# A change to a kernel

A Trainium2 kernel in raw Bass. Each change is traced through the code before it is run; then its result is given, and at the end why.

## The inputs

From the reference program:

~~~python
D_MODEL = 1024
BATCH = 1
SEQ = 1024
DEPTH = 1
HEAD_DIM = 64
N_HEADS = 4
BRANCH_W = N_HEADS * HEAD_DIM
N_BRANCH = 4
Q_BLOCK = 128
CMP_BLOCK = 32
SEL_BLOCK = 64
SEL_TOPK = 16
NSA_WINDOW = 512
SWA_WINDOW = 128
SWA_KV_HEADS = 2
RET_CHUNK = 128
RMS_EPS = 1e-6
LN_EPS = 1e-5
NEG_INF = -1e30
TINY = 1e-30
FORCED_SCORE = 1e4
IN_WIDTHS = (
    BRANCH_W, 6 * HEAD_DIM, 3 * N_HEADS, BRANCH_W,
    BRANCH_W, SWA_KV_HEADS * HEAD_DIM, SWA_KV_HEADS * HEAD_DIM, BRANCH_W,
    BRANCH_W, BRANCH_W, BRANCH_W, BRANCH_W,
    BRANCH_W, BRANCH_W, BRANCH_W, BRANCH_W,
)
IN_W = sum(IN_WIDTHS)
IN_OFFSETS = tuple(int(v) for v in np.cumsum(IN_WIDTHS)[:-1])
D_MIX = D_MODEL
D_CONF = D_MIX // 4
D_ATT = D_MIX // 4
D_SC = D_MIX // 4
D_POOL = D_MIX - D_CONF - D_ATT - D_SC
N_ATT_HEADS = D_ATT // HEAD_DIM
CONF_KERNEL = 31
SC_KERNEL = 3
POOL_WINDOWS = (2, 4, 8, 16)
N_POOL_GROUPS = len(POOL_WINDOWS)
POOL_GROUP_DIM = D_POOL // N_POOL_GROUPS
D_FF = 4 * D_MODEL
def setup_inputs(seed=0):
    out = dict(first_inputs(seed))
    for name, value in second_inputs(seed + 1).items():
        if name != "x":
            out[name + "_2"] = value
    return out
def setup_inputs(seed=0):
    import zlib
    import numpy as np
    out = dict(_drawn_inputs(seed))
    spreads = {}
    factors = {'b_ada': 3.53,
     'norm_g': 3.641,
     'cmp_pos': 8.0,
     'sink': 200.0,
     'b_forget_2': 8.0,
     'conf_ln_g_2': 3.643,
     'conf_ln_b_2': 21.35,
     'pool_scale_2': 2.775,
     'g_ple_pre_2': 5.764}
    for name, (base, spread) in spreads.items():
        noise = np.random.default_rng([zlib.crc32(name.encode()), seed]).standard_normal(out[name].shape)
        drawn = base * np.exp(spread * noise) if base else spread * noise
        out[name] = jnp.asarray(drawn.astype(out[name].dtype))
    for name, factor in factors.items():
        out[name] = (out[name] * factor).astype(out[name].dtype)
    return out
~~~

## The kernel

This version passes the check below. Parts that the changes do not touch are left out, as marked.

~~~python
from contextlib import ExitStack
import numpy as np
import concourse.bass as bass
from concourse import mybir
ALU = mybir.AluOpType
ACT = mybir.ActivationFunctionType
F32 = mybir.dt.float32
F32R = mybir.dt.float32r
BF16 = mybir.dt.bfloat16
I32 = mybir.dt.int32
AX = mybir.AxisListType.X
P = 128
S = 1024
D = 1024
NC = D // P
NB = S // P
H = 4
DH = 64
BW = H * DH
HALF = 512
# ... lines 21 to 32 left out
NGATE = 3 * H
NEIGHTH = 8
UPS = FF // P // NEIGHTH
def list_blocks():
    blocks = []
    def proj(br):
# ... lines 39 to 63 left out
BLOCKS = list_blocks()
INDEX = {name: b for b, (_, name) in enumerate(BLOCKS)}
BLOCK_LEN = [{"F": 8 * P, "M": 10 * P, "D": 8 * P}[kind] for kind, _ in BLOCKS]
BLOCK_OFF = [P * int(v) for v in np.cumsum([0] + BLOCK_LEN)]
def dense_part_events(names):
    return [("dense", INDEX[n], part) for n in names for part in range(4)]
def spread(dense, steps):
    out, done = [], 0
    for n, ev in enumerate(dense):
        out.append(ev)
        want = (n + 1) * len(steps) // len(dense)
# ... lines 75 to 84 stand in the diff
        out += dense_part_events([br + name]) + late
        late = [("turn", br + name)] if name[0] in "vtg" else []
    return out + late
def list_timeline():
    def merge_names(br):
        return [br + "m%d" % n for n in range(NC)]
    def z_events(br):
# ... lines 92 to 98 stand in the diff
    tl += spread(dense_part_events(merge_names("D")), soft_events(U_SWA, NSWA))
    tl += proj_events("C")
    tl += z_events("B")
    tl += spread(dense_part_events(merge_names("B")), [("stick", s) for s in range(NSTICK + 3)])
    tl += proj_events("A")
    tl += z_events("C")
    tl += spread(dense_part_events(merge_names("C")),
                 [ev for s in range(5) for ev in (("cmp", s), ("pause",), ("pause",))]
                 + soft_events(U_SEL, NSEL + NWIN))
    tl += z_events("A")
    tl += dense_part_events(merge_names("A"))
    tl += [("split_merged",)]
    tl += dense_part_events("o%d" % n for n in range(NC))
    tl += [("norm2",)]
# ... lines 113 to 119 stand in the diff
    rest = ["cb0", "ca0", "cb1", "ca1", "sh0", "sc0", "sb0", "sh1", "sc1", "sb1", "p0", "p1"]
    tl += spread(dense_part_events("E" + n for n in rest), steps)
    tl += [("mix",)]
    tl += dense_part_events("x%d" % n for n in range(NC))
    tl += [("norm3",)]
    for e in range(NEIGHTH):
        tl += dense_part_events("u%d_%d" % (e, n) for n in range(UPS))
# ... lines 127 to 132 left out
def number_tiles():
    g, tiles = 0, {}
    for ev in TIMELINE:
# ... lines 136 to 145 left out
        elif ev[0] == "mix":
            tiles["yE0"] = g
            g += 2
    tiles["yE1"] = tiles["yE0"] + 1
    return tiles
TILE = number_tiles()
# ... lines 152 to 168 stand in the diff
def stick_q0(s):
    _, half, j = STICK[s]
    return max(0, j * P - half * HALF)
def table_layout():
    at, out = 0, {}
    for name, n in [("dist", S), ("ident", P), ("strict", P), ("tri", P), ("negones", P), ("ones", P),
# ... lines 175 to 180 left out
VECS = {}
# ... lines 182 to 191 left out
def build(nc, xT, pT, wstream, wada, vecs, tables, rtables, cw1, cw2, wpw, wpool, out):
    with ExitStack() as ctx:
        base = 16512
        K = 256
        def at(name, kib, shape, dt=F32):
            return nc.alloc_sbuf_tensor_at(name, shape, dt, offset=base + int(kib * 1024))
        def psum(name, shape):
            return ctx.enter_context(nc.psum_tensor(name, shape, F32))
        def sem(name):
            return ctx.enter_context(nc.semaphore(name))
        xhi = at("xhi", 0, [P, NC, S], F32R)
        xlo = at("xlo", 32, [P, NC, S], F32R)
        ada0 = at("ada0", 0, [P, 8, D])
        ada1 = at("ada1", 32, [P, 8, D])
        mm = at("mm", 64, [P, NC, S])
# ... lines 207 to 230 left out
        brq = at("brq", 161, [P, 2, S])
        brk = at("brk", 169, [P, 2, S])
        brv = at("brv", 177, [P, 2, NB, P])
        dq = at("dq", 64, [P, 2, S])
# ... lines 235 to 242 stand in the diff
        zs = [at("zs%d" % i, 186 + 4 * i, [P, S]) for i in range(2)]
# ... lines 244 to 249 stand in the diff
        top = 194 + (NTABLE * 4 + 31) // 32 * 32 / 1024
        small_at = [top]
        def small(name, shape, dt=F32):
# ... lines 253 to 260 left out
        csil = small("csil", [P, 8])
# ... lines 262 to 279 left out
        def t_(name, a=0, n=None):
            o, w = TABLES[name]
            return tab[:, o + a:o + (w if n is None else a + n)]
# ... lines 283 to 285 left out
        slot = [psum("slot%d" % i, [P, S]) for i in range(2)]
        ps4 = psum("ps4", [P, S])
        ps6 = psum("ps6", [P, HALF])
        ps7 = psum("ps7", [P, HALF])
        psb = [ps4[:, 0:HALF], ps4[:, HALF:S]]
# ... lines 291 to 297 stand in the diff
            sem(n) for n in ("x_lo2", "pq_done", "pq_used", "tq_done", "tq_added", "n2_t", "res_odd", "turned"))
        w_hi, w_lo, tile_done = sem("w_hi"), sem("w_lo"), sem("tile_done")
        slot_free = [sem("slot_free0"), sem("slot_free1")]
        x_hi, x_lo, x_src = sem("x_hi"), sem("x_lo"), sem("x_src")
        y_src, y_hi, y_lo = sem("y_src"), sem("y_hi"), sem("y_lo")
        u_src, u_hi, u_lo = sem("u_src"), sem("u_hi"), sem("u_lo")
        prod_done, sum_done = sem("prod_done"), sem("sum_done")
        csil_done, mod_mm, mod_done, masks_done = sem("csil_done"), sem("mod_mm"), sem("mod_done"), sem("masks_done")
        chunk_ready, sq_done, sq_added, nsum, nstd, nrstd = (
            sem(n) for n in ("chunk_ready", "sq_done", "sq_added", "nsum", "nstd", "nrstd"))
        dve_chain, act_chain, pool_chain = sem("dve_chain"), sem("act_chain"), sem("pool_chain")
        s_scores, s_biased, s_negmax, s_exp, s_pt, s_ptsb, s_out, s_norm, s_esk = (
            sem(n) for n in ("s_scores", "s_biased", "s_negmax", "s_exp", "s_pt", "s_ptsb", "s_out", "s_norm", "s_esk"))
        r_s, r_st, r_qx, r_state, r_o, r_y, r_sq, r_var, ret_done = (
            sem(n) for n in ("r_s", "r_st", "r_qx", "r_state", "r_o", "r_y", "r_sq", "r_var", "ret_done"))
        k_z, k_abs, k_log, k_sp, k_sum, k_r, k_a, k_mask, k_o, k_y = (
            sem(n) for n in ("k_z", "k_abs", "k_log", "k_sp", "k_sum", "k_r", "k_a", "k_mask", "k_o", "k_y"))
        c_pos, c_h, c_hs, c_kv, c_kvs, c_s, c_sb, c_e, c_p, c_t, c_tb, c_o, c_y = (
            sem("c_%s" % n) for n in ("pos", "h", "hs", "kv", "kvs", "s", "sb", "e", "p", "t", "tb", "o", "y"))
        f_x, f_abs, f_log, f_c, f_ct, f_ci, f_bc, f_cb = (
            sem("f_%s" % n) for n in ("x", "abs", "log", "c", "ct", "ci", "bc", "cb"))
        conf_done, m_mean, m_cent, m_sq, m_var, m_std, m_hat, m_silu, m_pw, m_pool, m_pool_in, sc_done, pl_in, pl_done = (
# ... lines 320 to 325 stand in the diff
        def wait_evacuated(eng, name, extra=0):
            g = TILE[name] + extra
            eng.wait_ge(slot_free[g % 2], g // 2 + 1)
# ... lines 329 to 339 left out
        def operand_version(name):
            if name[0] in "DBCA":
                return 0
            return {"o": 1, "E": 2, "x": 3, "u": 4, "g": 5}[name[0]]
        def flat(t):
            a = t[:]
            return a.rearrange("p a b -> p (a b)") if len(a.shape) == 3 else a
        dtab = rtab[:, 0:4 * P]
        xi = rtab[:, 4 * P:6 * P].rearrange("p (t q) -> p t q", t=2)
# ... lines 349 to 362 stand in the diff
                n = BLOCK_LEN[b]
                src = wstream[BLOCK_OFF[b]:BLOCK_OFF[b] + P * n].rearrange("(p n) -> p n", p=P)
                sp.dma_start(raw[:, 0:n], src).then_inc(raw_in, 16)
# ... lines 366 to 372 stand in the diff
                elif ev == ("cmp", 0):
                    sp.wait_ge(k_y, H)
                    sp.dma_start(cw1s[:], cw1).then_inc(cmp_in, 16)
                    sp.dma_start(cw2s[:], cw2).then_inc(cmp_in, 16)
                elif ev[0] == "split_merged":
                    for n in range(NC):
                        wait_split(sp, 1, n)
                        sp.dma_start(mm[:, n, :], xT[:, n, :]).then_inc(xres_in, 16)
                elif ev[0] == "norm2":
                    for n in range(NC):
                        sp.wait_ge(chunk_ready, n + 1)
                        sp.dma_start(res_dram[:, n, :], mm[:, n, :]).then_inc(res_out, 16)
                elif ev[0] == "mix":
                    sp.wait_ge(pl_done, 2)
                    sp.dma_start(wpws[:], wpw).then_inc(pw_in, 16)
                    sp.dma_start(wpls[:], wpool).then_inc(pw_in, 16)
                elif ev[0] == "dense" and ev[2] == 0 and BLOCKS[ev[1]][1] == "x1":
                    sp.wait_ge(res_out, 16 * NC)
                    wait_tile(sp, TILE["yE1"])
# ... lines 392 to 404 left out
        def _(pe):
            mm_ = nc.tensor.matmul
# ... lines 407 to 421 left out
            def dense(b, part):
# ... lines 423 to 486 left out
            def chunk_sums(k, j):
                if k:
                    pe.wait_ge(nstd, k)
                for n in range(NC):
                    pe.wait_ge(pq_done, 8 * j + n + 1)
                    for half in range(2):
                        o = mm_(psb[half], t_("ones"), sbuf[n % 2][:, half * HALF:(half + 1) * HALF],
                                start=n == 0, stop=n == 7)
                    if n < 7:
                        o.then_inc(pq_used, 1)
                o.then_inc(nsum, 1)
            def retention(n):
                if n < NB:
# ... lines 500 to 506 left out
                    for h in (0, 2, 1, 3):
                        if h == 1:
                            ordered(o)
                        r0 = DH * (h % 2)
# ... lines 511 to 514 left out
                    if n < NB - 1:
                        for h in range(H):
                            r0 = DH * (h % 2)
# ... lines 518 to 521 left out
                if n >= 1:
# ... lines 523 to 529 left out
                    for h in (0, 2, 1, 3):
                        if h == 1:
                            ordered(o)
                        r0 = DH * (h % 2)
# ... lines 534 to 549 left out
            def soft(u, first, count):
                m = u - 3
                if first <= m < first + count:
                    ph, h, i, lo, nb = unit(m)
# ... lines 554 to 571 left out
                if u < first + count:
                    ph, h, i, lo, nb = unit(u)
                    if u == first:
# ... lines 575 to 579 left out
                        elif ph == "SEL":
                            pe.wait_ge(c_y, 4)
                        elif ph == "FGT":
                            wait_evacuated(pe, "Ef")
                            wait_evacuated(pe, "Ek1")
# ... lines 585 to 597 stand in the diff
                            o = mm_(ps4[:, w - P:w], identb[:], upb[:], start=False, stop=True,
                                    skip_group_check=True)
                    o.then_inc(s_scores, 1)
                m = u - 2
                if first <= m < first + count and batches(m) > 1:
                    transposes(m, 1)
            def stick(s):
                if s < NSTICK:
                    h, half, j = STICK[s]
                    c0 = stick_q0(s)
                    r0 = DH * (h % 2)
                    if s == 0:
# ... lines 610 to 612 left out
                        pe.wait_ge(s_norm, NSWA)
# ... lines 614 to 618 left out
                if 2 <= s < NSTICK + 2:
                    m = s - 2
                    h, half, j = STICK[m]
                    c0 = stick_q0(m)
                    first = j == 4 * half + 3
# ... lines 624 to 631 left out
                if s >= 3:
                    m = s - 3
                    h, half, j = STICK[m]
                    c0 = stick_q0(m)
# ... lines 636 to 646 left out
            def compress(s):
# ... lines 648 to 661 left out
                elif s == 2:
# ... lines 663 to 665 left out
                    for h in (0, 2, 1, 3):
                        if h == 1:
                            ordered(o)
                        r0 = DH * (h % 2)
# ... lines 670 to 684 left out
                elif s == 4:
                    pe.wait_ge(c_tb, 2)
                    for h in range(H):
                        if h:
                            pe.wait_ge(c_y, h)
                        for i in (0, 4, 1, 5, 2, 6, 3, 7):
                            if 0 < i < 4:
                                ordered(o)
                            r0 = 32 * (i % 4)
# ... lines 694 to 697 left out
            def forget_prep(s):
                if s == 0:
                    pe.wait_ge(f_c, 1)
                    for tb in range(NB):
                        o = nc.tensor.transpose(ps7[:, tb * 4:tb * 4 + 4], ct[0:4, tb * P:(tb + 1) * P],
# ... lines 703 to 731 stand in the diff
                            pe.wait_ge(ret_done, 1)
                        elif ev[1] == "B":
                            pe.wait_ge(s_norm, NSWA)
                        elif ev[1] == "C":
                            pe.wait_ge(k_y, H)
                        else:
                            pe.wait_ge(s_norm, NSWA + NSEL + NWIN)
# ... lines 739 to 807 left out
        def _(act):
# ... lines 809 to 816 left out
            def square(k, j, n, src):
# ... lines 818 to 821 left out
                dst = pbuf[0] if n == 0 else sbuf[n % 2]
# ... lines 823 to 829 left out
            def std(k):
# ... lines 831 to 833 left out
                nc.scalar.activation(pbuf[1][:], ps4[:], ACT.Sqrt, bias=t_("eps6"), scale=1.0 / D).then_inc(nstd, 1)
            def evacuate(b):
                kind, name = BLOCKS[b]
                g = TILE[name]
                if name[0] in "DBCAE" and name[1] in "qk" and name[2:] in ("0", "1"):
# ... lines 839 to 841 left out
                    dst = ((dq if q else dk) if name[0] == "D" else (brq if q else brk))[:, t, :]
                    nc.scalar.activation(dst, slot[g % 2][:], ACT.Copy,
                                         scale=QSCALE if q else 1.0).then_inc(slot_free[g % 2], 1)
                elif name == "Acmp":
                    wait_tile(act, g)
                    nc.scalar.activation(acmp[:], slot[g % 2][:], ACT.Copy).then_inc(slot_free[g % 2], 1)
                elif name[0] in "DBCAE" and name[1] in "vtg":
                    br, t = name[0], int(name[2])
                    rows = NGATE if name[1] == "g" else P
                    wait_tile(act, g)
                    if name[1] == "t":
# ... lines 853 to 862 stand in the diff
                                         ACT.Sigmoid if name[1] == "g" else ACT.Copy).then_inc(slot_free[g % 2], 1)
                elif name[0] in "DBCA" and name[1] == "z":
                    r, t = BRANCHES.index(name[0]), int(name[2])
# ... lines 866 to 884 stand in the diff
                    square(1, 0, n, mm[:, n, :])
                    if n >= 3:
                        act.wait_ge(tq_added, n - 2)
                    nc.scalar.activation((acc2 if n == 0 else sqr2[n % 2])[:], mm[:, n, :], ACT.Square,
                                         scale=v_("final_g", n, 1)).then_inc(tq_done, 1)
                elif name == "Ef":
                    wait_tile(act, g)
                    nc.scalar.activation(ct[0:4, :], slot[g % 2][0:4, :], ACT.Identity, bias=v_("bf")[0:4, :]
                                         ).then_inc(slot_free[g % 2], 1)
# ... lines 894 to 943 left out
            def soft(u, first, count):
# ... lines 945 to 954 left out
                if u < first + count:
                    ph, h, i, lo, nb = unit(u)
# ... lines 957 to 964 left out
            def stick(s):
                if 2 <= s < NSTICK + 2:
                    m = s - 2
                    c0 = stick_q0(m)
# ... lines 969 to 972 left out
                if s < NSTICK:
                    c0 = stick_q0(s)
# ... lines 975 to 985 left out
            for ev in TIMELINE:
# ... lines 987 to 991 left out
                elif ev[0] == "ytrans":
                    br, n = ev[1], ev[2]
                    r = BRANCHES.index(br)
                    wait_evacuated(act, "y%s%d" % (br, n))
                    if r:
                        wait_tile(act, last_tile(INDEX[BRANCHES[r - 1] + "m7"]))
                    nc.scalar.activation(yhi[:, n, :], zs[n][:], ACT.Copy).then_inc(y_hi, 1)
                elif ev[0] == "retnorm":
                    act.wait_ge(r_var, 1)
                    nc.scalar.activation(st32[:, 2, :], st32[:, 1, :], ACT.Sqrt, bias=t_("eps5"),
                                         scale=1.0 / DH).then_inc(r_sq, 1)
                elif ev[0] == "soft":
                    if ev[2] == U_FGT and ev[1] < U_FGT + NFGT and unit(ev[1])[2] == 0:
# ... lines 1005 to 1011 stand in the diff
                    if ev[1] == 1:
                        act.wait_ge(c_h, 1)
# ... lines 1014 to 1018 left out
                        nc.scalar.activation(kct[:], ps6[:, 0:NCMP], ACT.Copy).then_inc(c_kvs, 1)
                        nc.scalar.activation(vc4[:], ps7[:, 0:DH], ACT.Copy).then_inc(c_kvs, 1)
# ... lines 1021 to 1098 left out
        def _(pool):
            tt = nc.gpsimd.tensor_tensor
# ... lines 1101 to 1125 left out
            def link(ins):
                chain[0] += 1
                ins.then_inc(pool_chain, 1)
                pool.wait_ge(pool_chain, chain[0])
            def window_sums(t):
# ... lines 1131 to 1137 left out
                src = v
                for step in range(1 + 2 * t + 1):
                    last = step == 2 * t + 1
                    sh = 1 << step
                    dst = zs[step % 2]
                    link(nc.gpsimd.tensor_copy(dst[:, 0:sh], src[:, 0:sh]))
                    ins = tt(dst[:, sh:S], src[:, sh:S], src[:, 0:S - sh], ALU.add)
                    if last:
                        ins.then_inc(pl_in, 1)
                    else:
                        link(ins)
                    src = dst
            split_weights(0)
            for ev in TIMELINE:
                if ev[0] == "dense":
                    kind, name = BLOCKS[ev[1]]
                    if ev[2] == 0 and ev[1] + 1 < nblocks:
                        split_weights(ev[1] + 1)
                    if ev[2] == 3:
# ... lines 1157 to 1163 stand in the diff
                            if n:
                                pool.wait_ge(tq_done, n + 1)
                                if n > 1:
                                    pool.wait_ge(tq_added, n - 1)
                                tt(acc2[:], acc2[:], sqr2[n % 2][:], ALU.add).then_inc(tq_added, 1)
                        elif name[0] == "x":
                            add_square(1, int(name[1]))
                        elif name[0] == "u":
                            e, n = (int(v) for v in name[1:].split("_"))
                            pool.wait_ge(u_hi, UPS * e + n + 1)
                            tt(ulo[:, n, :], tbuf[n % 2][:], uhi[:, n, :].bitcast(F32), ALU.subtract
                               ).then_inc(u_lo, 1)
                        elif name[0] == "g":
                            add_square(2, int(name[1]))
                        elif name in ("Ep0", "Ep1"):
                            window_sums(int(name[2]))
# ... lines 1180 to 1185 stand in the diff
                        pool.wait_ge(rtab_in, 16)
                        wait_evacuated(pool, "Dq0")
                        wait_evacuated(pool, "Dq1")
# ... lines 1189 to 1193 left out
                elif ev[0] == "stick":
                    m = ev[1] - 2
                    if 0 <= m < NSTICK and STICK_DIAG[m]:
                        c0 = stick_q0(m)
# ... lines 1198 to 1202 left out
                    if 0 <= m < NSTICK:
                        h, half, j = STICK[m]
                        c0 = stick_q0(m)
# ... lines 1206 to 1239 left out
        def _(dve):
            v = nc.vector
            chain = [0]
            def link(ins):
                chain[0] += 1
                ins.then_inc(dve_chain, 1)
                dve.wait_ge(dve_chain, chain[0])
# ... lines 1247 to 1252 left out
            def add_residual(k, j, post):
# ... lines 1254 to 1256 left out
                for n in range(NC):
                    scaled(mm[:, n, :], mm[:, n, :], v_(post, n, 1), t_ready)
                    if n % 2 == 0:
                        dve.wait_ge(t_ready, 8 * j + n + 1)
                        v.tensor_tensor(res[:, n, :], res[:, n, :], mm[:, n, :], ALU.add).then_inc(res_added, 1)
# ... lines 1262 to 1266 left out
            def copy_out(name, dst, extra=0):
                g = TILE[name] + extra
                wait_tile(dve, g)
                v.tensor_copy(dst, slot[g % 2][:]).then_inc(slot_free[g % 2], 1)
            def evacuate(b):
                kind, name = BLOCKS[b]
                g = TILE[name]
                if name[0] in "DBCA" and name[1] == "m":
# ... lines 1275 to 1282 stand in the diff
                    wait_tile(dve, g)
                    dve.wait_ge(xres_in, 16 * NC)
                    v.scalar_tensor_tensor(out=mm[:, n, :], in0=slot[g % 2][:], scalar=mod[:, 16 + n:17 + n],
                                           in1=mm[:, n, :], op0=ALU.mult, op1=ALU.add).then_inc(slot_free[g % 2], 1)
# ... lines 1287 to 1296 left out
                elif name in ("Eca0", "Eca1"):
# ... lines 1298 to 1300 left out
                    v.tensor_tensor(cu[:, t, :], slot[g % 2][:], zs[0][:], ALU.mult).then_inc(slot_free[g % 2], 1)
# ... lines 1302 to 1322 left out
                elif name in ("Ep0", "Ep1"):
# ... lines 1324 to 1326 left out
                    for r0, z in ((0, zs[0]), (DH, zs[1])):
# ... lines 1328 to 1332 left out
                        ins = v.tensor_tensor(ply[rr, t, 0:16], ply[rr, t, 0:16], vv[rr, 0:16], ALU.subtract)
# ... lines 1334 to 1423 left out
            def stick(s):
# ... lines 1425 to 1432 left out
                if 1 <= s <= NSTICK:
# ... lines 1434 to 1439 left out
                    if STICK_DIAG[m]:
                        link(ins)
                        ins = v.tensor_tensor(t[:, c0:c0 + P], t[:, c0:c0 + P], t_("strict"), ALU.mult)
# ... lines 1443 to 1450 left out
            def retention(n):
                if n < NB:
# ... lines 1453 to 1458 left out
                    if n < NB - 1:
                        for t in range(2):
                            u = ps6[:, t * DH:(t + 1) * DH]
                            if n == 0:
                                ins = v.tensor_copy(rst[:, 1, t, :], u)
                            else:
                                if t == 0:
                                    dve.wait_ge(r_state, n)
                                ins = v.scalar_tensor_tensor(out=rst[:, n + 1, t, :], in0=rst[:, n, t, :],
# ... lines 1468 to 1491 left out
            def compress(s):
# ... lines 1493 to 1497 left out
                elif s == 2:
# ... lines 1499 to 1508 left out
                    v.tensor_tensor(s3, s3, wide_(st32[:, 0, :]), ALU.add).then_inc(c_sb, 1)
# ... lines 1510 to 1516 left out
                elif s == 4:
                    wait_evacuated(dve, "turned Ag1")
                    wait_tile(dve, TILE["yC1"])
                    for h in range(H):
                        dve.wait_ge(c_o, h + 1)
                        v.tensor_tensor(ytok[:, :, h * DH:(h + 1) * DH], ps7[:].rearrange("p (b d) -> p b d", b=NB),
                                        gates[:, :, 3 * h:3 * h + 1].to_broadcast([P, NB, DH]), ALU.mult
                                        ).then_inc(c_y, 1)
            dve.wait_ge(small_in, 32)
            link(v.tensor_copy(identb[:], t_("ident")))
            link(v.tensor_copy(upb[:], t_("up")))
# ... lines 1528 to 1533 stand in the diff
            link(v.tensor_scalar(gmul[:], mod[:, 8:16], 1.0, None, ALU.add))
            v.tensor_tensor(gmul[:], gmul[:], v_("norm_g"), ALU.mult).then_inc(mod_done, 1)
            for ev in TIMELINE:
                if ev[0] == "dense":
                    if ev[2] == 3:
                        evacuate(ev[1])
                elif ev[0] == "ytrans":
                    br, n = ev[1], ev[2]
                    g = TILE["y%s%d" % (br, n)]
                    wait_tile(dve, g)
                    wait_evacuated(dve, "%sz%d" % (br, n))
                    v.tensor_tensor(zs[n][:], slot[g % 2][:], zs[n][:], ALU.mult).then_inc(slot_free[g % 2], 1)
# ... lines 1546 to 1557 stand in the diff
                    stick(ev[1])
                elif ev[0] == "cmp":
                    compress(ev[1])
                elif ev[0] == "conv":
# ... lines 1562 to 1567 left out
                    if k < 30:
                        ins = v.scalar_tensor_tensor(out=cacc[:, t, sh:S], in0=cu[:, t, 0:S - sh], scalar=w,
# ... lines 1570 to 1572 left out
                        else:
                            ins.then_inc(conf_done, 1)
# ... lines 1575 to 1713 left out
        elif name in ("Bk0", "Bk1"):
# ... lines 1715 to 1724 left out
        elif name[0] in "ox":
# ... lines 1726 to 1761 left out
    o, _ = VECS["bf"]
# ... lines 1763 to 1766 left out
def kernel(**inputs):
# ... lines 1768 to 1791 left out
    args = [nc.dram_tensor(k, a.shape, F32, kind="ExternalInput").ap() for k, a in arrays.items()]
    args.append(nc.dram_tensor("outT", (P, NC, S), F32, kind="ExternalOutput").ap())
# ... lines 1794 to 1797 left out
~~~

## The check

Each version is built for the chip and then run in the instruction-level simulator with its race detector on. The run must end, and the outputs must be finite and agree with the reference within bounds. A version can fail by a data race, a semaphore race, a deadlock, NaN or inf, wrong values, a read of memory that it has not written, or a refusal by the build. The simulator fills memory that was never written with NaN and refuses most reads of bytes that still belong to an earlier tile.

## Change 1, to the kernel above

~~~diff
--- before.py
+++ after.py
@@ -75,10 +75,32 @@
         out.extend(steps[done:want])
         done = want
     return out
+def unit(u):
+    ph, r = ("SWA", "SEL", "WIN", "FGT")[u // 32], u % 32
+    if ph == "FGT":
+        h, i = r // NB, r % NB
+    else:
+        h, i = 2 * (r // 16) + r % 2, r % 16 // 2
+    lo = {"SWA": max(0, i - 1), "SEL": 0, "WIN": max(0, i - 4), "FGT": 0}[ph]
+    return ph, h, i, lo, i + 1 - lo
+KTILE = [{"SWA": unit(u)[1] // 2, "SEL": 0, "WIN": 1, "FGT": unit(u)[1] // 2}[unit(u)[0]] for u in range(128)]
+KSPLITS = [u for u in range(128) if u == 0 or (unit(u)[0], KTILE[u]) != (unit(u - 1)[0], KTILE[u - 1])]
+QKEY = [(unit(u)[0], unit(u)[1] // 2, unit(u)[2]) for u in range(128)]
+QFIRST = [u for u in range(128) if u == 0 or QKEY[u] != QKEY[u - 1]]
+QLAST = [u - 1 for u in QFIRST[1:]] + [127]
+QID = [int(np.searchsorted(QFIRST, u, side="right")) - 1 for u in range(128)]
+def batches(u):
+    return -(-unit(u)[4] // 4)
+BATCH_END = [int(v) for v in np.cumsum([batches(u) for u in range(128)])]
 NRET, NSTICK, NSWA, NSEL, NWIN, NFGT = NB, H * 12, 32, 32, 32, 32
 U_SWA, U_SEL, U_WIN, U_FGT = 0, 32, 64, 96
 def soft_events(first, n):
-    return [("soft", first + u, first, n) for u in range(n + 3)]
+    out = []
+    for u in range(first, first + n + 3):
+        if u < first + n and u in KSPLITS:
+            out.append(("ksplit", u))
+        out.append(("soft", u, first, n))
+    return out
 def proj_events(br):
     out, late = [], []
     for name in NPROJ[br]:
@@ -92,7 +114,9 @@
         ev = dense_part_events([br + "z0", br + "z1"])
         return ev + [("ytrans", br, 0), ("ytrans", br, 1)]
     tl = [("norm1",)]
-    tl += proj_events("D") + [("gate_mod",)]
+    proj = proj_events("D")
+    middle = proj.index(("dense", INDEX["Dk0"], 0))
+    tl += proj[:middle] + [("gate_mod",)] + proj[middle:]
     ret = [("ret", n) for n in range(NB + 1)] + [("retnorm",)]
     tl += spread(proj_events("B"), ret)
     tl += z_events("D")
@@ -113,7 +137,7 @@
     tl += proj_events("E")
     soft = [("fprep", 0)] + soft_events(U_FGT, NFGT)
     taps = [("conv", t, k) for t in range(2) for k in range(31)]
-    steps, soft = soft[:17], soft[17:]
+    steps, soft = soft[:18], soft[18:]
     while soft or taps:
         steps += taps[:3] + soft[:1]
         taps, soft = taps[3:], soft[1:]
@@ -152,17 +176,6 @@
 def last_tile(b):
     kind, name = BLOCKS[b]
     return TILE[name] + (1 if kind in "MD" else 0)
-def unit(u):
-    ph, r = ("SWA", "SEL", "WIN", "FGT")[u // 32], u % 32
-    if ph == "FGT":
-        h, i = r // NB, r % NB
-    else:
-        i, h = r // H, r % H
-    lo = {"SWA": max(0, i - 1), "SEL": 0, "WIN": max(0, i - 4), "FGT": 0}[ph]
-    return ph, h, i, lo, i + 1 - lo
-def batches(u):
-    return -(-unit(u)[4] // 4)
-BATCH_END = [int(v) for v in np.cumsum([batches(u) for u in range(128)])]
 STICK = [(h, half, j) for h in range(H) for half in range(2) for j in range(4 * half + 3, -1, -1)]
 STICK_DIAG = [j * P >= half * HALF for _, half, j in STICK]
 DIAG_COUNT = [int(v) for v in np.cumsum(STICK_DIAG)]
@@ -235,8 +248,12 @@
         dk = at("dk", 72, [P, 2, S])
         dv = at("dv", 80, [P, 2, NB, P])
         dt_ = at("dt", 88, [P, 2, NB, P])
+        brkl = at("brkl", 169, [P, 2, S], F32R)
+        khi = at("khi", 190, [P, S], F32R)
+        qp = at("qp", 181, [P, 2, 2, P], F32R)
         acmp = at("acmp", 181, [P, S])
         ada2 = [at("ada20", 129, [P, 8, HALF]), at("ada21", 161, [P, 8, HALF])]
+        ada_sum = [at("ada_sum%d" % i, kib, [P, D]) for i, kib in enumerate((186, 190, 153))]
         acc2 = at("acc2", 161, [P, S])
         sqr2 = [at("sqr2%d" % i, 165 + 4 * i, [P, S]) for i in range(2)]
         res = at("res", 161, [P, NC, S])
@@ -244,6 +261,8 @@
         cacc = at("cacc", 64, [P, 2, S])
         scy = at("scy", 72, [P, 2, S])
         ply = at("ply", 80, [P, 2, S])
+        khif = at("khif", 80, [P, S], F32R)
+        qpf = at("qpf", 84, [P, 2, 2, P], F32R)
         su = at("su", 88, [P, S])
         sx = at("sx", 92, [P, S])
         tab = at("tab", 194, [P, NTABLE])
@@ -291,7 +310,7 @@
         skz = [psb[0], psb[1], ps6]
         res_dram = nc.dram_tensor("res_dram", [P, NC, S], F32, kind="Internal").ap()
         small_in, x_in, raw_in, rtab_in = (sem(n) for n in ("small_in", "x_in", "raw_in", "rtab_in"))
-        ada_in = [sem("ada_in%d" % i) for i in range(3)]
+        ada_in = [[sem("ada_in%d%d" % (i, half)) for half in range(2)] for i in range(3)]
         cmp_in, xres_in, res_out, res_in, p_in, pw_in, out_done = (
             sem(n) for n in ("cmp_in", "xres_in", "res_out", "res_in", "p_in", "pw_in", "out_done"))
         x_lo2, pq_done, pq_used, tq_done, tq_added, n2_t, res_odd, turned = (
@@ -320,6 +339,8 @@
             sem(n) for n in ("conf_done", "m_mean", "m_cent", "m_sq", "m_var", "m_std", "m_hat", "m_silu", "m_pw",
                              "m_pool", "m_pool_in", "sc_done", "pl_in", "pl_done"))
         pe_order = sem("pe_order")
+        kh_done, kl_done, qh_done, ql_done, ada_acc = (
+            sem(n) for n in ("kh_done", "kl_done", "qh_done", "ql_done", "ada_acc"))
         res_added, t_ready, napplied, mix_src, m_pw_in = (
             sem(n) for n in ("res_added", "t_ready", "napplied", "mix_src", "m_pw_in"))
         nblocks = len(BLOCKS)
@@ -349,14 +370,24 @@
         zt = rtab[:, 6 * P:8 * P].rearrange("p (t q) -> p t q", t=2)
         mix_sources = [(4, scy[:, 0, :]), (5, scy[:, 1, :]), (2, pbuf[0][:]), (3, pbuf[1][:]),
                        (6, ply[:, 0, :]), (7, ply[:, 1, :]), (0, cu[:, 0, :]), (1, cu[:, 1, :])]
+        def query_ids(u, first, count):
+            ids = [QID[v] for v in ((u, u + 1) if u == first else (u + 1,)) if v < first + count and v in QFIRST]
+            return ids
+        def q_parts(m):
+            ring = qpf if QKEY[QFIRST[m]][0] == "FGT" else qp
+            return ring[:, m % 2, 0, :], ring[:, m % 2, 1, :]
         block = ctx.enter_context(nc.Block())
         @block.sync
         def _(sp):
             sp.dma_start(vec[:], vecs).then_inc(small_in, 16)
             sp.dma_start(tab[:], tables).then_inc(small_in, 16)
-            sp.dma_start(ada1[:], wada[1]).then_inc(ada_in[1], 16)
+            for half in range(2):
+                sp.dma_start(ada1[:, 4 * half:4 * half + 4, :], wada[1][:, 4 * half:4 * half + 4, :]
+                             ).then_inc(ada_in[1][half], 16)
             sp.dma_start(mm[:], xT).then_inc(x_in, 16)
-            sp.dma_start(ada0[:], wada[0]).then_inc(ada_in[0], 16)
+            for half in range(2):
+                sp.dma_start(ada0[:, 4 * half:4 * half + 4, :], wada[0][:, 4 * half:4 * half + 4, :]
+                             ).then_inc(ada_in[0][half], 16)
             def load_weights(b):
                 if b >= 1:
                     sp.wait_ge(w_lo, b)
@@ -366,7 +397,7 @@
             load_weights(0)
             sp.dma_start(rtab[:], rtables).then_inc(rtab_in, 16)
             for half in range(2):
-                sp.dma_start(ada2[half][:], wada[2][:, :, half * HALF:(half + 1) * HALF]).then_inc(ada_in[2], 16)
+                sp.dma_start(ada2[half][:], wada[2][:, :, half * HALF:(half + 1) * HALF]).then_inc(ada_in[2][half], 16)
             for ev in TIMELINE:
                 if ev[0] == "dense" and ev[2] == 1 and ev[1] + 1 < nblocks:
                     load_weights(ev[1] + 1)
@@ -585,13 +616,17 @@
                     if u >= 1:
                         pe.wait_ge(s_biased, u)
                     r0 = DH * (h % 2)
-                    kt = {"SWA": h // 2, "SEL": 0, "WIN": 1, "FGT": h // 2}[ph]
+                    pe.wait_ge(kl_done, sum(k <= u for k in KSPLITS))
+                    pe.wait_ge(ql_done, QID[u] + 1)
+                    q_h, q_l = q_parts(QID[u])
+                    k_h, k_l = khif if ph == "FGT" else khi, brkl[:, KTILE[u], :]
                     w = nb * P
                     low = (ph == "SWA" and i >= 1) or (ph == "WIN" and i >= 4)
                     for c0 in range(0, w, HALF):
                         c1 = min(w, c0 + HALF)
-                        o = mm_(ps4[:, c0:c1], brq[r0:r0 + DH, h // 2, i * P:(i + 1) * P],
-                                brk[r0:r0 + DH, kt, lo * P + c0:lo * P + c1], start=True, stop=True)
+                        for j, (q_, k_) in enumerate(((q_h, k_h), (q_h, k_l), (q_l, k_h))):
+                            o = mm_(ps4[:, c0:c1], q_[r0:r0 + DH, :], k_[r0:r0 + DH, lo * P + c0:lo * P + c1],
+                                    start=j == 0, stop=j == 2)
                         if low and c0 == 0:
                             o = mm_(ps4[:, 0:P], identb[:], lowb[:], start=False, stop=True, skip_group_check=True)
                         if ph == "FGT" and c1 == w:
@@ -703,29 +738,23 @@
                                                 t_("ident")[0:4, 0:4])
                     o.then_inc(f_ct, 1)
             pe.wait_ge(small_in, 32)
-            pe.wait_ge(csil_done, 1)
-            def modulation(t, tiles):
-                for n, a in enumerate(tiles):
-                    for kc in range(8):
-                        o = mm_(ps6[:, 8 * t + n:8 * t + n + 1], a[:, kc, :], csil[:, kc:kc + 1],
-                                start=kc == 0, stop=kc == 7)
+            def modulation(t):
+                pe.wait_ge(ada_acc, {1: 1, 0: 2, 2: 3}[t])
+                for n in range(NC):
+                    o = mm_(ps6[:, 8 * t + n:8 * t + n + 1], ada_sum[t][:, n * P:(n + 1) * P], t_("ones", 0, 1),
+                            start=True, stop=True)
                 return o
-            for t, a in ((1, ada1), (0, ada0)):
-                pe.wait_ge(ada_in[t], 16)
-                o = modulation(t, [a[:, :, n * P:(n + 1) * P] for n in range(NC)])
-                if t == 1:
-                    chunk_sums(0, 0)
-            o.then_inc(mod_mm, 1)
+            modulation(1)
+            chunk_sums(0, 0)
+            modulation(0).then_inc(mod_mm, 1)
             for ev in TIMELINE:
                 if ev[0] == "dense":
                     dense(ev[1], ev[2])
                 elif ev[0] == "turn":
                     turn(ev[1])
                 elif ev[0] == "gate_mod":
-                    pe.wait_ge(ada_in[2], 32)
                     pe.wait_ge(mod_done, 1)
-                    modulation(2, [ada2[n // 4][:, :, n % 4 * P:(n % 4 + 1) * P] for n in range(NC)]
-                               ).then_inc(mod_mm, 1)
+                    modulation(2).then_inc(mod_mm, 1)
                 elif ev[0] == "ytrans":
                     if ev[2] == 0:
                         if ev[1] == "D":
@@ -853,10 +882,14 @@
                         wait_tile(act, TILE["turned Dv%d" % t])
                     elif br == "B":
                         wait_tile(act, TILE["turned Dt%d" % t])
+                    elif br == "C" and t == 0:
+                        wait_evacuated(act, "Dm7", 1)
                     elif br == "C":
-                        wait_evacuated(act, "Dm%d" % (6 + t), 1)
+                        act.wait_ge(s_scores, NSWA)
+                    elif br == "A" and t == 0:
+                        act.wait_ge(sum_done, 8)
                     elif br == "A":
-                        act.wait_ge(sum_done, 6 + t + 1)
+                        act.wait_ge(y_lo, 4)
                     elif br == "E":
                         wait_all_split(act, 2)
                     nc.scalar.activation(zs[t][0:rows, :], slot[g % 2][0:rows, :],
@@ -866,19 +899,21 @@
                     wait_tile(act, g)
                     if r < 3:
                         wait_tile(act, TILE["turned " + ("Bv0", "Cv%d" % t, "Av0" if t == 0 else "Ag1")[r]])
+                    elif t == 0:
+                        act.wait_ge(sum_done, 8 * (r - 1))
                     else:
-                        act.wait_ge(sum_done, 8 * (r - 2) + 6 + t + 1)
+                        act.wait_ge(s_scores, U_FGT)
                     nc.scalar.activation(zs[t][:], slot[g % 2][:], ACT.Silu).then_inc(slot_free[g % 2], 1)
                 elif name[0] in "DBCA" and name[1] == "m":
                     r, n = BRANCHES.index(name[0]), int(name[2])
                     wait_tile(act, g)
-                    if n < 2:
-                        act.wait_ge(y_lo, 2 * r + n + 1)
+                    if n == 0:
+                        act.wait_ge(y_lo, 2 * r + 1)
                     elif r == 0:
-                        wait_evacuated(act, "Dm%d" % (n - 2), 1)
+                        wait_evacuated(act, "Dm%d" % (n - 1), 1)
                     else:
-                        act.wait_ge(sum_done, 8 * (r - 1) + n - 1)
-                    nc.scalar.activation(zs[n % 2][:], slot[g % 2][:], ACT.Sigmoid).then_inc(slot_free[g % 2], 1)
+                        act.wait_ge(sum_done, 8 * (r - 1) + n)
+                    nc.scalar.activation(zs[0][:], slot[g % 2][:], ACT.Sigmoid).then_inc(slot_free[g % 2], 1)
                 elif name[0] == "o":
                     wait_evacuated(act, name)
                     n = int(name[1])
@@ -1005,7 +1040,26 @@
                         h = unit(ev[1])[1]
                         act.wait_ge(f_bc, h + 1)
                         nc.scalar.activation(cb[:], ps4[:], ACT.Copy).then_inc(f_cb, 1)
+                    for m in query_ids(*ev[1:]):
+                        ph, t, i = QKEY[QFIRST[m]]
+                        wait_evacuated(act, {"SWA": "B", "FGT": "E"}.get(ph, "A") + "q%d" % t)
+                        if m >= 2:
+                            act.wait_ge(s_scores, QLAST[m - 2] + 1)
+                        nc.scalar.activation(q_parts(m)[0], brq[:, t, i * P:(i + 1) * P], ACT.Copy
+                                             ).then_inc(qh_done, 1)
                     soft(ev[1], ev[2], ev[3])
+                elif ev[0] == "ksplit":
+                    u = ev[1]
+                    ph, t = unit(u)[0], KTILE[u]
+                    wait_evacuated(act, {"SWA": "B", "FGT": "E"}.get(ph, "A") + "k%d" % t)
+                    if ph == "FGT":
+                        act.wait_ge(res_out, 16 * NC)
+                    else:
+                        act.wait_ge(y_lo, 2 if ph == "SWA" else 6)
+                    if u:
+                        act.wait_ge(s_scores, u)
+                    nc.scalar.activation((khif if ph == "FGT" else khi)[:], brk[:, t, :], ACT.Copy
+                                         ).then_inc(kh_done, 1)
                 elif ev[0] == "stick":
                     stick(ev[1])
                 elif ev[0] == "cmp":
@@ -1157,7 +1211,7 @@
                         if name[0] in "BCA" and name[1] == "m":
                             r, n = BRANCHES.index(name[0]), int(name[2])
                             wait_evacuated(pool, name, 1)
-                            tt(mm[:, n, :], mm[:, n, :], zs[n % 2][:], ALU.add).then_inc(sum_done, 1)
+                            tt(mm[:, n, :], mm[:, n, :], zs[0][:], ALU.add).then_inc(sum_done, 1)
                         elif name[0] == "o":
                             n = int(name[1])
                             add_square(0, n)
@@ -1180,6 +1234,12 @@
                 elif ev[0] == "ytrans":
                     r = BRANCHES.index(ev[1])
                     split_narrow(2 * r + ev[2], zs[ev[2]][:])
+                elif ev[0] == "soft":
+                    for m in query_ids(*ev[1:]):
+                        _, t, i = QKEY[QFIRST[m]]
+                        q_h, q_l = q_parts(m)
+                        pool.wait_ge(qh_done, m + 1)
+                        tt(q_l, brq[:, t, i * P:(i + 1) * P], q_h.bitcast(F32), ALU.subtract).then_inc(ql_done, 1)
                 elif ev[0] == "ret" and 1 <= ev[1] < NB:
                     n = ev[1]
                     if n == 1:
@@ -1275,8 +1335,8 @@
                     r, n = BRANCHES.index(name[0]), int(name[2])
                     wait_tile(dve, g + 1)
                     wait_evacuated(dve, name)
-                    dst = mm[:, n, :] if r == 0 else zs[n % 2][:]
-                    v.tensor_tensor(dst, slot[(g + 1) % 2][:], zs[n % 2][:], ALU.mult
+                    dst = mm[:, n, :] if r == 0 else zs[0][:]
+                    v.tensor_tensor(dst, slot[(g + 1) % 2][:], zs[0][:], ALU.mult
                                     ).then_inc(slot_free[(g + 1) % 2], 1)
                 elif name[0] == "o":
                     n = int(name[1])
@@ -1528,6 +1588,23 @@
             link(v.tensor_copy(lowb[:], t_("low")))
             link(v.memset(fac[:], 1.0))
             v.tensor_scalar(nsink[:], v_("sink"), -1.0, None, ALU.mult).then_inc(masks_done, 1)
+            def ada_products(t, tiles):
+                for kc, parts in enumerate(tiles):
+                    for cols, src, loaded in parts:
+                        dve.wait_ge(ada_in[t][loaded], 16)
+                        dst = ada_sum[t][:, cols]
+                        if kc == 0:
+                            ins = v.tensor_scalar(dst, src, csil[:, 0:1], None, ALU.mult)
+                        else:
+                            ins = v.scalar_tensor_tensor(out=dst, in0=src, scalar=csil[:, kc:kc + 1], in1=dst,
+                                                         op0=ALU.mult, op1=ALU.add)
+                        if kc == 7 and (cols.stop == D):
+                            ins.then_inc(ada_acc, 1)
+                        else:
+                            link(ins)
+            dve.wait_ge(csil_done, 1)
+            for t, a in ((1, ada1), (0, ada0)):
+                ada_products(t, [[(slice(0, D), a[:, kc, :], kc // 4)] for kc in range(8)])
             dve.wait_ge(mod_mm, 1)
             link(v.tensor_tensor(fgp[:], v_("final_g"), v_("g_mix_pre"), ALU.mult))
             link(v.tensor_tensor(mod[:, 0:16], ps6[:, 0:16], v_("b_ada", 0, 16), ALU.add))
@@ -1546,12 +1623,20 @@
                 elif ev[0] == "turn":
                     turn(ev[1])
                 elif ev[0] == "gate_mod":
+                    ada_products(2, [[(slice(half * HALF, (half + 1) * HALF), ada2[half][:, kc, :], half)
+                                      for half in range(2)] for kc in range(8)])
                     dve.wait_ge(mod_mm, 2)
                     v.tensor_tensor(mod[:, 16:24], ps6[:, 16:24], v_("b_ada", 16, 8), ALU.add).then_inc(mod_done, 1)
                 elif ev[0] == "ret":
                     retention(ev[1])
                 elif ev[0] == "retnorm":
                     retention_norm()
+                elif ev[0] == "ksplit":
+                    u = ev[1]
+                    dve.wait_ge(kh_done, KSPLITS.index(u) + 1)
+                    v.tensor_tensor(brkl[:, KTILE[u], :], brk[:, KTILE[u], :],
+                                    (khif if u >= U_FGT else khi)[:].bitcast(F32), ALU.subtract
+                                    ).then_inc(kl_done, 1)
                 elif ev[0] == "soft":
                     soft(ev[1], ev[2], ev[3])
                 elif ev[0] == "stick":
~~~

### Trace

1. Hunks in order.
- `unit` moves up and reorders SWA/SEL/WIN heads. It adds `KTILE`, `KSPLITS`, `QFIRST`, `QLAST`, `QID` and the `ksplit` events.
- `gate_mod` moves before `Dk0`; the steps slice goes from 17 to 18.
- New SBUF names: `brkl` 169 (over `brk`), `khi` 190 (over `zs[1]`), `qp` 181, `ada_sum` at 186, 190 and 153, `khif` 80, `qpf` 84.
- `ada_in` becomes six semaphores. New: `kh_done`, `kl_done`, `qh_done`, `ql_done`, `ada_acc`.
- PE scores become three F32R products. Modulation becomes DVE sums plus a ones matmul into `ps6`.
- ACT waits for `zs` change; merges use `zs[0]` only.
- ACT, Pool and DVE gain the splits.

2. Unit order. For r=0,1,2: (h,i) = (0,0),(1,0),(0,1). r=15 is (1,7), r=16 is (2,0), r=31 is (3,7). All 32 pairs appear once. `KSPLITS` = 0, 16, 32, 64, 96, 112, since FGT has h=r//8 and tile 1 starts at 112. Consumers indexed by `unit` follow. The DVE softmax body is left out, so a dependence there on head-innermost order cannot be judged.

3. Is K split safe in place? ACT: `activation(khi, brk[:, t, :])` then `kh_done`. DVE waits `KSPLITS.index(u) + 1` and writes `brkl[:, KTILE[u], :]` over its own input at equal addresses, dtype size and step. PE waits `kl_done >= sum(k <= u)`: 1 at u=0, 2 at 16, 6 at 112. The full value of each tile is not needed later: SWA splits 0 then 1, SEL splits 0, WIN splits 1. Compression uses `kct`. The next writer of `brk` is the C or A evacuation, gated by `wait_tile` on a dense tile that PE issues after all scores. The Trainium skill says matmuls complete in program order, so that gate covers the PE reads.

4. Can `khi` be rewritten early? `act.wait_ge(s_scores, u)`: at u=16 units 0 to 15 are scored. DVE's read of `khi` preceded `kl_done`, which PE waited for. Closed in both directions.

5. `khi` against `zs[1]`. SWA waits `y_lo` 2, so Pool has split both D tiles. The next `zs[1]` writer is `Cv1`, with `s_scores >= 32`. `Bz1` waits for turned `Cv1`. `Ag1` waits `y_lo` 4, Pool's read of B's second tile. `Cz1` waits for turned `Ag1`. SEL's split waits `y_lo` 6. `Az1` waits `s_scores` 96. Every handover has a wait of the right count.

6. `zs[0]` alone. D: `Dm0` waits `y_lo` 1 and `Dm1` waits `Dm0` evacuated by DVE, which reads and finishes with `zs[0]`. B: `Bm0` waits `y_lo` 3, `Bm1` waits `sum_done` 1, `Bm7` waits 7. C: `Cm1` waits 9. A: `Am1` waits 17. `Cv0` waits for `Dm7`, `Av0` waits `sum_done` 8, `Az0` waits 16. DVE and Pool both switched to `zs[0]`, so no reader stays on the parity index.

7. Query ring. In SWA, `QFIRST` = 0,2,4..., so m=u/2. At event 0 only m=0 is made, since u=1 is not first. Event 1 makes m=1; event 3 makes m=2 and waits `s_scores >= QLAST[0]+1 = 2`, units PE issues at events 0 and 1. At event 32, m=16 waits 30. In FGT each unit is its own id: event 96 makes 48 and 49, and 49 waits 96. Event 110 makes unit 111's and waits 110. PE waits `ql_done >= QID[u]+1`, supplied one event ahead or in the first event. No wait asks for a score that itself needs that query.

8. Is there a cycle at a split? At u=16 ACT stands at `ksplit` with `s_scores` 16. PE's unit 15 needs `s_biased` 15 and query 7, made by ACT at event 13. DVE reaches its split only after its event 15. At u=112 ACT needs 112 scores; unit 111's query came from event 110. Nothing waits forward. ACT's `f_bc` wait at 96 precedes its queries; the PE broadcast call is left out, so its place relative to the score waits is not visible.

9. `qp` at 181 to 183 against `brv[:,1]` and `acmp`. `Cv1` is put in `zs[1]` only after 32 SWA scores, so the turned tile reaches `brv[:,1]` later. `acmp` is consumed before ACT passes the compression events, whose c_kv results depend on it; SEL queries come later on ACT. The B branch has one 128-wide value tile, so SWA leaves `brv[:,1]` free.

10. `khif` at 80 to 84 and `qpf` at 84 to 86 lie in `mm`, later `ply`. ACT waits `res_out >= 128`; queries follow on ACT. Does `ply` overwrite them while FGT runs? Soft list: 1+35+2 = 38 events; 18 go first and 20 remain, with 62 taps, so 100 steps over 48 dense parts. `Ep0` part 3 is n=43, with 43*100//48 = 89 steps before it. The soft event of round r is at 18+4r+3; unit 127 is the fourth from last, r=16, step 85. It precedes `Ep0`'s end on PE, and the first 44 parts' final tile completion orders DVE after it. The three drain events score nothing. The margin is thin but holds.

11. Modulation. `ada_acc`: t=1 increments once at kc 7, t=0 likewise, t=2 only in the half with `cols.stop == D`; `link` orders the half before it. PE waits 1, 2, 3. Each in-place accumulation waits through `dve_chain` for the one before it, which meets the DRAIN warning on same-engine reads. Halves loaded: kc//4 picks the right semaphore. The ones matmul has K=128, M=128, N=1, fp32 into `ps6`; each column is a closed single-matmul group, so clearing bank bits costs no data. PE dropped `csil_done`, which DVE now waits for; `ones` is covered by `small_in`.

12. `ada_sum` memory. 186 and 190 are `zs`, first overwritten after dense tiles that PE issues behind modulation. `ada_sum[2]` at 153 to 157 sits among buffers left out; who owns those bytes during `Dq` cannot be read. `ada2` spans 129 to 145 and 161 to 177, disjoint from it. `gate_mod` still precedes B's `brq` evacuation, and PE waits `mod_done` 1 before touching `ps6` again.

13. Row tiles and banks. Heads alternate r0=0 and 64 per unit, and the skill warns that different row tiles may not share a bank concurrently. `pe.wait_ge(s_biased, u)` means the preceding unit completed and was read, so they are separated. Within a unit all three products use one r0, with start at j=0 and stop at j=2. Both operands are F32R, written as F32R by ACT, Pool or DVE; Pool touches SBUF only.

14. Precision: hi*hi + hi*lo + lo*hi drops only lo*lo, and compression scores stay as they were. Semaphores total about 128, below the 256 on the core, of which some are reserved.

15. Weighing: no printed line yields a fault. The riskiest access is `khif`/`qpf` under `ply`, closed by the step count in 10, and `khi` under `zs[1]`, closed by `act.wait_ge(s_scores, NSWA)`. What remains is unseen: the owner of 153 and the softmax body's order assumptions. The forecast is a pass.

Verdict before the run: it passes the check (chance of passing: 76 in 100).

### Result

The version passed the check.

## Why change 1 passed

A near version failed with a semaphore race:

~~~text
SemaphoreRace: DVE (I-17459) waits for semaphore $105 ada_in1 >= 16, which can be met by SP (I-144) (incremented it to 16) and also by SP (I-145) (incremented it to 32): on hardware the wait may pass after either.
~~~

From that version to this one:

~~~diff
--- before.py
+++ after.py
@@ -311,5 +311,5 @@
         res_dram = nc.dram_tensor("res_dram", [P, NC, S], F32, kind="Internal").ap()
         small_in, x_in, raw_in, rtab_in = (sem(n) for n in ("small_in", "x_in", "raw_in", "rtab_in"))
-        ada_in = [sem("ada_in%d" % i) for i in range(3)]
+        ada_in = [[sem("ada_in%d%d" % (i, half)) for half in range(2)] for i in range(3)]
         cmp_in, xres_in, res_out, res_in, p_in, pw_in, out_done = (
             sem(n) for n in ("cmp_in", "xres_in", "res_out", "res_in", "p_in", "pw_in", "out_done"))
@@ -384,9 +384,9 @@
             for half in range(2):
                 sp.dma_start(ada1[:, 4 * half:4 * half + 4, :], wada[1][:, 4 * half:4 * half + 4, :]
-                             ).then_inc(ada_in[1], 16)
+                             ).then_inc(ada_in[1][half], 16)
             sp.dma_start(mm[:], xT).then_inc(x_in, 16)
             for half in range(2):
                 sp.dma_start(ada0[:, 4 * half:4 * half + 4, :], wada[0][:, 4 * half:4 * half + 4, :]
-                             ).then_inc(ada_in[0], 16)
+                             ).then_inc(ada_in[0][half], 16)
             def load_weights(b):
                 if b >= 1:
@@ -398,5 +398,5 @@
             sp.dma_start(rtab[:], rtables).then_inc(rtab_in, 16)
             for half in range(2):
-                sp.dma_start(ada2[half][:], wada[2][:, :, half * HALF:(half + 1) * HALF]).then_inc(ada_in[2], 16)
+                sp.dma_start(ada2[half][:], wada[2][:, :, half * HALF:(half + 1) * HALF]).then_inc(ada_in[2][half], 16)
             for ev in TIMELINE:
                 if ev[0] == "dense" and ev[2] == 1 and ev[1] + 1 < nblocks:
@@ -1592,5 +1592,5 @@
                 for kc, parts in enumerate(tiles):
                     for cols, src, loaded in parts:
-                        dve.wait_ge(ada_in[t], loaded)
+                        dve.wait_ge(ada_in[t][loaded], 16)
                         dst = ada_sum[t][:, cols]
                         if kc == 0:
@@ -1605,5 +1605,5 @@
             dve.wait_ge(csil_done, 1)
             for t, a in ((1, ada1), (0, ada0)):
-                ada_products(t, [[(slice(0, D), a[:, kc, :], 16 * (kc // 4 + 1))] for kc in range(8)])
+                ada_products(t, [[(slice(0, D), a[:, kc, :], kc // 4)] for kc in range(8)])
             dve.wait_ge(mod_mm, 1)
             link(v.tensor_tensor(fgp[:], v_("final_g"), v_("g_mix_pre"), ALU.mult))
@@ -1624,5 +1624,5 @@
                     turn(ev[1])
                 elif ev[0] == "gate_mod":
-                    ada_products(2, [[(slice(half * HALF, (half + 1) * HALF), ada2[half][:, kc, :], 32)
+                    ada_products(2, [[(slice(half * HALF, (half + 1) * HALF), ada2[half][:, kc, :], half)
                                       for half in range(2)] for kc in range(8)])
                     dve.wait_ge(mod_mm, 2)
~~~

The easiest place to break is the DVE start on half of a modulation weight. `ada_products` runs on kc 0 to 3 once the first half of `ada1` is in, while the second load may still be in flight.

This version has `ada_in[1][half]`: each semaphore has one DMA adding 16, and `dve.wait_ge(ada_in[t][loaded], 16)` with `kc // 4` names the half that is read. Only one increment can meet each wait.

In the near version both SP loads of `ada1` added 16 to one `ada_in[1]`, and kc 0 to 3 waited for `16 * (kc // 4 + 1)` = 16. The message names that wait, DVE I-17459 on `ada_in1 >= 16`, and SP I-144 and I-145 as increments that can meet it. `ada_in[0]` had the same pattern (likely also refused; not run past the first message). `ada_in[2]` waited for the full 32.

The message states the rule. The skill's DMA page gives the chip's reason: up to 16 engines finish independently, so a later DMA's early completions can fill the count before the first has landed. It asks for one semaphore per in-flight slot.

The trace in hindsight. The forecast was right. Step 11 decided this place, but only by "kc//4 picks the right semaphore"; it did not ask whether two in-flight loads share one semaphore with a wait for only 16 of their 32, the fault of the near version.

Step 13 is false in "Heads alternate r0=0 and 64 per unit": in FGT h = r // 8, so r0 changes only every eight units. It also leaves out the `identb` mask matmuls, which span 128 rows.

Step 3 is false in "The next writer of `brk` is the C or A evacuation" for the SEL and WIN splits. The SEL tile's bytes are next written by the `sqr2[1]` squares at 169 in the `o` events, the WIN tile's by `res` in `norm2`, and both later by the E evacuation. These writes come behind dense tiles that PE issues after those scores, so its conclusion stands.

Steps 2, 8, 12 and 14 rested partly on left-out lines: softmax body, broadcast call, owner of 153, compression scores. The pass settles these for the simulator only, the chip not run. The counts of 100 steps, unit 127 at step 85 against 89, and 128 semaphores recount correctly.

To carry over. When one DMA load is split so that its consumer can start on the first part, check that every partial wait has a semaphore that only that part's DMA increments, or that each increment it does not count is ordered after the wait or after the increments it counts; for loads in flight together with no such order, a shared count is sound only for the full total.
